# A change to a kernel

A Trainium2 kernel in Tile for eight cores. Each change is traced through the code before it is run; then its result is given, and at the end why.

## The inputs

From the reference program:

~~~python
D_MODEL = 1024
BATCH = 1
SEQ = 256
DEPTH = 1
D_CONV = D_MODEL // 2
CONV_WIDTH = 31
N_RNN_HEADS = 4
RNN_HEAD_DIM = 128
D_RNN = N_RNN_HEADS * RNN_HEAD_DIM
RNN_CHUNK = 64
N_ATT_HEADS = 8
D_LATENT = 128
ATT_HEAD_DIM = 64
D_ATT = N_ATT_HEADS * ATT_HEAD_DIM
N_IDX_HEADS = 4
IDX_HEAD_DIM = 64
TOPK_MAX = 256
Q_BLOCK = 128
N_BUCKETS = 32
MAX_EXACT = N_BUCKETS // 2
MAX_DISTANCE = 128
N_EXPERTS = 32
TOPK_EXPERTS = 4
D_EXPERT = 256
D_SHARED = 256
ROUTE_SCALE = 2.5
MOE_BLOCK = 128
N_BRANCH = 3
DEEPNORM_ALPHA = (2 * DEPTH) ** 0.25
DEEPNORM_BETA = (8 * DEPTH) ** -0.25
LN_EPS = 1e-5
SPLITS = (2 * D_CONV,
          D_RNN, D_RNN, D_RNN, D_RNN,
          N_ATT_HEADS * D_LATENT, D_LATENT,
          N_IDX_HEADS * IDX_HEAD_DIM, IDX_HEAD_DIM, N_IDX_HEADS,
          N_BRANCH * D_MODEL)
N_IN = sum(SPLITS)
kernel_name = "hybrid_conv_hgrn2_dsa_moe_deepnorm"
~~~

The reference program's inputs, by name, type and shape, before any split over the cores:

~~~text
x: bfloat16 [1, 256, 1024]
ln_in_g: bfloat16 [1024]
ln_in_b: bfloat16 [1024]
w_in: bfloat16 [1, 1024, 7620]
b_in: bfloat16 [1, 7620]
conv_dw: bfloat16 [1, 31, 512]
conv_b: bfloat16 [1, 512]
conv_ln_g: bfloat16 [1, 512]
conv_ln_b: bfloat16 [1, 512]
w_conv_proj: bfloat16 [1, 512, 1024]
hgrn_gamma: bfloat16 [1, 512]
hgrn_norm_g: bfloat16 [1, 512]
w_rnn_proj: bfloat16 [1, 512, 1024]
kv_norm_g: bfloat16 [1, 128]
w_uv: bfloat16 [1, 8, 128, 64]
w_att_proj: bfloat16 [1, 512, 1024]
rel_bias: bfloat16 [32, 8]
w_out: bfloat16 [1, 1024, 1024]
ln_mix_g: bfloat16 [1, 1024]
ln_mix_b: bfloat16 [1, 1024]
router_w: bfloat16 [1, 1024, 32]
router_b: bfloat16 [1, 32]
w_expert_gu: bfloat16 [1, 32, 1024, 512]
w_expert_dn: bfloat16 [1, 32, 256, 1024]
w_shared_gu: bfloat16 [1, 1024, 512]
w_shared_dn: bfloat16 [1, 256, 1024]
ln_ffn_g: bfloat16 [1, 1024]
ln_ffn_b: bfloat16 [1, 1024]
~~~

## The kernel

This version passes the check below. Parts that the changes do not touch are left out, as marked.

~~~python
import contextlib
import math
import numpy as np
import concourse.bass as bass
from concourse import mybir
F32 = mybir.dt.float32
F16 = mybir.dt.float16
BF = mybir.dt.bfloat16
AL = mybir.AluOpType
AF = mybir.ActivationFunctionType
AX = mybir.AxisListType
EPS = 1e-5
ALPHA = 2.0 ** 0.25
NEG = -1e30
def input_shard_spec():
    ax = ("core_a", "core_b", "hbm")
    return {
        "x": (None, ax, None),
        "w_expert_gu": (None, ax, None, None),
        "w_expert_dn": (None, ax, None, None),
        "rel_bias": (None, ax),
    }
def _bucket(n):
    nf = np.maximum(n, 1).astype(np.float32)
    large = 16 + (np.log(nf / np.float32(16)) / np.float32(math.log(8.0)) * 16).astype(np.int32)
    return np.where(n < 16, n, np.minimum(large, 31))
def kernel(tc, ins, outs):
    nc = tc.nc
    out = outs[0]
    V, S_, P_, T_ = nc.vector, nc.scalar, nc.gpsimd, nc.tensor
# ... lines 31 to 34 left out
    GR = [list(range(8))]
    TAGS = dict(l1n="ln", l2n="ln", l3n="ln", l1sq="lsq", l2sq="lsq", l3sq="lsq", z1="z", z2="z", m1="fT", m2_="th", pe="gmx", qa="qa", ol="qa",
# ... lines 37 to 78 left out
    NC = 18
# ... lines 80 to 103 left out
    d_row = nc.dram_tensor("d_row", [512], BF)
    with tc.sbuf_pool(name="sb", bufs=1) as sb, tc.psum_pool(name="pp", bufs=8) as pp:
        def ps(dt=F32):
            return pp.tile([128, 512 if dt == F32 else 1024], dt, name="ps", tag="ps")
        def t(name, shape, dt=F32):
            return sb.tile(shape, dt, name=name, tag=TAGS.get(name, name))
# ... lines 110 to 112 left out
        def ld(out, in_):
            i = nc.sync.dma_start(out=out, in_=in_)
            if gate[0] is not None:
                tc.add_manual_dep(i.ins, gate[0].ins.name, dep, reason="load window")
            return i
# ... lines 118 to 127 left out
        def gbload(j, n, f=ld):
            v = ins[n] if len(ins[n].shape) == 1 else ins[n][0]
            f(out=gb[:, j], in_=v.rearrange("(q c) -> q c", q=4))
# ... lines 131 to 140 left out
        def wload(name, off, n):
            w = t(name, [128, 8, n], BF)
            ld(out=w[:], in_=w_in[:, :, bass.ds(off, n)])
            return w
        lp(out=P64[26:34], in_=ins["conv_b"][0].rearrange("(r c) -> r c", c=64))
        lp(out=P64[0:2], in_=ins["kv_norm_g"][0].rearrange("(r c) -> r c", c=64))
        wix = t("wix", [128, 8, 452], BF); ld(out=wix[:], in_=w_in[:, :, 4096:4548])
        wrm = t("wrm", [1, 2]); S_.activation(wrm[:], one32[:, 0:2], AF.Tanh)
        I16 = Cb1[:, 0:128].bitcast(F16)
        rep = Cb1[0:4, 128:256]
# ... lines 151 to 163 left out
        def loads_1():
            wcv = t("wcv", [128, 8, 128], BF)
            ld(out=wcv[:, :, 0:64], in_=w_in[:, :, bass.ds(64 * pid, 64)])
            ld(out=wcv[:, :, 64:128], in_=w_in[:, :, bass.ds(512 + 64 * pid, 64)])
            waq = wload("waq", 3072 + 128 * pid, 128)
            return wcv, waq
        def loads_2():
            oth = 256 * pih + 64 - 64 * pid
            wvg = t("wvg", [128, 8, 192], BF)
            ld(out=wvg[:, :, 0:64], in_=w_in[:, :, bass.ds(2048 + 64 * pid, 64)])
            ld(out=wvg[:, :, 64:128], in_=w_in[:, :, bass.ds(2048 + oth, 64)])
            ld(out=wvg[:, :, 128:192], in_=w_in[:, :, bass.ds(2560 + 64 * pid, 64)])
            wuv = t("wuv", [128, 64], BF)
            ld(out=wuv[:], in_=ins["w_uv"][0, bass.ds(pid, 1)].rearrange("o p v -> (o p) v"))
            ld(out=Cb2[:], in_=d_cb2[:, :])
            return wvg, wuv
        def loads_3():
            wat = t("wat", [64, 8, 128], BF)
            ld(out=wat[:], in_=ins["w_att_proj"][0].rearrange("(r p) n -> p r n", p=64)[:, :, bass.ds(128 * pid, 128)])
            wo = t("wo", [128, 1024], BF)
            ld(out=wo[:], in_=ins["w_out"][0, bass.ds(128 * pid, 128), :])
            wr = t("wr", [128, 8, 32], BF)
            ld(out=wr[:], in_=ins["router_w"][0].rearrange("(k p) n -> p k n", p=128))
            rbb = t("rbb", [32, 32], BF)
            ld(out=rbb[:], in_=ins["router_b"][0:1, :].broadcast_to([32, 32]))
            return wat, wo, wr, rbb
# ... lines 190 to 193 left out
        def load_gu(e, js=(0, 1)):
            v = ins["w_expert_gu"][0, e].rearrange("(k p) n -> p k n", p=128)
            for j in js:
                ld(out=wgu[:, e, 4 * j:4 * j + 4], in_=v[:, 4 * j:4 * j + 4])
        def load_dn(e):
            ld(out=wdn[:, e], in_=ins["w_expert_dn"][0, e].rearrange("(k p) n -> p k n", p=128))
        def load_sh():
            v = ins["w_shared_gu"][0].rearrange("(k p) n -> p k n", p=128)
            ld(out=wsg[:, :, 0:32], in_=v[:, :, bass.ds(32 * pid, 32)])
            ld(out=wsg[:, :, 32:64], in_=v[:, :, bass.ds(256 + 32 * pid, 32)])
            ld(out=wsd[:], in_=ins["w_shared_dn"][0, bass.ds(32 * pid, 32), :])
# ... lines 205 to 216 left out
        part = sb.tile([128, 2, 2, 1024], F16, name="part", tag="part")
        mpart = sb.tile([128, 2, 1024], F16, name="mpart", tag="mpart")
# ... lines 219 to 222 left out
        with tc.collective(replica_groups=GR, shared_outs=[hTh[:], hTl[:], pk1[:], pkc[:], mkT[:], cst[:], crT[:], atT[:], zr[:], h2T[:], grv[:], fin[:], cnr[:]], sems=18) as cc:
            def ag(dst, src, pat, k):
                return cc.remote_dma_broadcast_einops(dst, src, remote_sem=cc.sems[k], repeat=pat)
            gbs = t("gbs", [128, 6, 256])
            def gbcast(j, keep=False):
                q = ps()
                for h in range(2):
                    T_.matmul(q[:, 256 * h:256 * h + 256], lhsT=rep, rhs=gb[:, 2 * j + h], start=True, stop=True)
                if keep:
                    return q[:].rearrange("p (a b) -> p a b", a=2)
                S_.copy(gbs[:, 2 * j:2 * j + 2].rearrange("p a b -> p (a b)"), q[:])
            def warm(n):
                q = ps()
                for _ in range(n):
                    T_.matmul(q[:, 0:256], lhsT=wz[:, 0:128], rhs=wz[:], start=True, stop=True)
            lnp = [None]
            def lnorm(x, j, nm, dst, ssum=None, gbp=None):
                st = t(nm + "st", [128, 3]); m2 = t(nm + "m2", [128, 4])
                if ssum is None:
                    V.tensor_reduce(out=st[:, 0:1], in_=x, axis=AX.X, op=AL.add)
                else:
                    st = ssum
                sqj = t(nm + "sq", [128, 256])
                if j:
                    P_.tensor_scalar(out=st[:, 2:3], in0=st[:, 0:1], scalar1=-1.0, scalar2=None, op0=AL.mult)
                V.scalar_tensor_tensor(out=sqj[:], in0=x, scalar=1.0, in1=x, op0=AL.mult, op1=AL.mult, accum_out=st[:, 1:2])
                if not j:
                    V.tensor_scalar(out=st[:, 2:3], in0=st[:, 0:1], scalar1=-1.0, scalar2=None, op0=AL.mult)
# ... lines 251 to 256 left out
                else:
                    gbp = gbs[:, 2 * j:2 * j + 2]
                V.tensor_scalar(out=m2[:, 2:3], in0=q[:, 0:1], scalar1=q[:, 2:3], scalar2=q[:, 1:2], op0=AL.mult, op1=AL.add)
                lnp[0] = P_.tensor_tensor(out=m2[:, 3:4], in0=m2[:, 2:3], in1=c_half[:, 0:1], op=AL.pow)
                n = t(nm + "n", [128, 256])
                V.scalar_tensor_tensor(out=n[:], in0=x, scalar=q[:, 0:1], in1=gbp[:, 0], op0=AL.subtract, op1=AL.mult)
                for d in dst:
                    V.scalar_tensor_tensor(out=d, in0=n[:], scalar=m2[:, 3:4], in1=gbp[:, 1], op0=AL.mult, op1=AL.add)
            sp_ = [None]
            def split(src, hi, lo):
                sp_[0] = S_.copy(hi, src)
                return V.tensor_tensor(out=lo, in0=src, in1=hi, op=AL.subtract)
# ... lines 269 to 284 left out
            with tc.manual_schedule(engines={mybir.EngineType.PE}):
# ... lines 286 to 289 left out
                with tc.issue_after(lnp[0].ins):
                    U = t("U", [128, 288], F16); P_.memset(U[:], 0.0)
                    PT = t("PT", [128, 3, 128]); P_.memset(PT[:], 0.0)
                    I32 = t("I32", [128, 128]); P_.tensor_copy(I32[:], I16)
                    MQ = [t(f"MQ{l}", [128, 128 >> l, 2], F16 if l > 2 else F32) for l in range(7)]
                    MK = [t(f"MK{l}", [128, 128 >> l, 2], F16 if l > 2 else F32) for l in range(7)]
# ... lines 296 to 300 left out
                def own(x, k):
                    return x[:, 32 * k:32 * k + 32]
                def hv(k, lo=False):
                    return (hTl if lo else hTh)[:, :, 32 * k:32 * k + 32]
                def projT(w, both=False):
                    q = ps()
                    xs = (False, True) if both else (False,)
                    n = 0
                    for lo in xs:
                        for k in range(8):
                            T_.matmul(q[:, 0:256], lhsT=w(k), rhs=hv(k, lo), start=(n == 0), stop=(n == 8 * len(xs) - 1)); n += 1
                    return q
# ... lines 313 to 315 left out
                def idx(o, c0, c1):
                    n = 0
                    for x in (hoh, hol):
                        for k in range(8):
                            T_.matmul(o, lhsT=wix[:, k, c0:c1], rhs=own(x, k), start=(n == 0), stop=(n == 15)); n += 1
# ... lines 321 to 325 left out
                for x in (hoh, hol):
                    for k in range(8):
                        T_.matmul(pk[0:68, 0:32], lhsT=wix[:, k, 384:452], rhs=own(x, k), start=(n == 0), stop=(n == 15)); n += 1
                bch = t("bch", [128, NC]); V.tensor_scalar(out=bch[:], in0=bcf[:], scalar1=0.5, scalar2=None, op0=AL.mult)
                k1 = t("k1", [128, 2, 32], F16); ck = t("ck", [128, 2, 32], F16)
                kif = t("kif", [128, 32])
                for o_ in (0, 64):
                    V.tensor_scalar(out=kif[o_:o_ + 64], in0=pk[0:64, 0:32], scalar1=bcf[0:64, 10:11], scalar2=None, op0=AL.add)
                V.tensor_copy(k1[:, 0], kif[:])
                k1i = V.tensor_tensor(out=k1[:, 1], in0=kif[:], in1=k1[:, 0], op=AL.subtract)
# ... lines 336 to 338 left out
                idx(pq[:, 32:64], 256, 384)
                with tc.issue_after(k1i.ins):
                    qif = t("qif", [64, 4, 32]); qi2 = t("qi2", [128, 128], F16)
                    for h in range(4):
                        r = slice(64 * (h % 2), 64 * (h % 2) + 64)
                        qfi = V.tensor_scalar(out=qif[:, h], in0=pq[r, 32 * (h // 2):32 * (h // 2) + 32], scalar1=bcf[r, 8 + h // 2:9 + h // 2], scalar2=None, op0=AL.add)
                        if h == 0:
                            gate[0] = qfi
# ... lines 347 to 350 left out
                for hf in range(2):
                    T_.matmul(q[64 * hf:64 * hf + 64, 0:16], lhsT=dws[:, hf], rhs=Cb1[0:16, 320:336], start=True, stop=True, tile_position=(0, 64 * hf))
                with tc.issue_after(sp_[0].ins):
                    dwT = t("dwT", [128, 16], BF); S_.copy(dwT[:], q[:, 0:16])
                    rrow = t("rrow", [1, 512], BF); S_.copy(rrow[:], qT5[0:1, :])
                dg = t("dg", [128, 16, 64], BF)
                P_.tensor_tensor(out=dg[:], in0=Cb1[:, 256:320].unsqueeze(1).broadcast_to([128, 16, 64]), in1=dwT[:].unsqueeze(2).broadcast_to([128, 16, 64]), op=AL.mult)
                with tc.issue_after(k1i.ins):
                    w4 = t("w4", [128, 128])
                    V.scalar_tensor_tensor(out=w4[64:68].rearrange("p (h t) -> p h t", h=4), in0=pk[64:68, 0:32].unsqueeze(1).broadcast_to([4, 4, 32]), scalar=bcf[64:68, 13:14], in1=Cf[64:68, 164:292].rearrange("p (h t) -> p h t", h=4), op0=AL.add, op1=AL.mult)
                pw = ps()
                T_.matmul(pw[:, 0:1], lhsT=w4[64:68], rhs=onef[64:68, 0:1], start=True, stop=True)
# ... lines 363 to 366 left out
                for j in range(2):
                    T_.matmul(q[64 * j:64 * j + 64, 0:4], lhsT=P64[:], rhs=pcs[0:35, NC * (2 + j) + 13:NC * (2 + j) + 17], start=True, stop=True, tile_position=(0, 64 * j))
                with tc.issue_after(qli.ins):
                    bcp = t("bcp", [128, 4]); V.tensor_copy(bcp[:], q[:, 0:4])
                with tc.issue_after(qli.ins):
                    bph = t("bph", [128, 4]); V.tensor_scalar(out=bph[:], in0=bcp[:], scalar1=0.5, scalar2=None, op0=AL.mult)
                    kvg = bcp[:, 1:2]
                    qsc = t("qsc", [128, 2]); V.tensor_scalar(out=qsc[:, 0:1], in0=kvg, scalar1=-128.0 ** -0.5, scalar2=None, op0=AL.mult)
                    V.tensor_tensor(out=qsc[:, 1:2], in0=qsc[:, 0:1], in1=bcf[:, 0:1], op=AL.mult)
                    V.tensor_scalar(out=cn[:], in0=pc, scalar1=bcf[:, 17:18], scalar2=None, op0=AL.add)
                warm(4)
                wrq = wload("wrq", 1024 + 128 * pih, 128)
# ... lines 379 to 382 left out
                HK = t("HK", [128, 256], BF)
# ... lines 384 to 396 left out
                for k in range(4, 8):
                    T_.matmul(pf[:, 0:256], lhsT=wrf[:, k], rhs=hv(k), start=(k == 0), stop=(k == 7))
                fT = t("fT", [128, 256]); th = t("th", [128, 256])
                pt32 = part[:].rearrange("p a b c -> p (a b c)").bitcast(F32).rearrange("p (l x) -> p l x", x=256)
                Qf, Kf = pt32[:, 0:4], pt32[:, 4:7]
# ... lines 402 to 404 left out
                T_.matmul(qr[0:32, 0:256], lhsT=Cf[:, 128:160], rhs=rl[:], start=True, stop=True)
                S_.activation(sqc[:], pc, AF.Square, bias=bcf[:, 17:18])
                prs = ps()
                T_.matmul(prs[0:32, 0:1], lhsT=sqc[:], rhs=onef[:, 0:1], start=True, stop=True)
                warm(2)
                S_.activation(th[:], pf[:, 0:256], AF.Tanh, bias=bch[:, 2:3], scale=0.5)
                pq_ = ps()
                for k in range(8):
                    T_.matmul(pq_[:, 0:256], lhsT=wrq[:, k], rhs=hv(k), start=(k == 0), stop=(k == 7))
                thv = th[:].rearrange("p (g b) -> p g b", b=2)
                S_.activation(Kf[:, 0], th[:], AF.Identity, bias=hlf[:, 0:1], scale=-0.5)
                S_.activation(MK[0][:, :, 0], thv[:, :, 1], AF.Identity, bias=hlf[:, 0:1], scale=0.5)
                S_.activation(MQ[0][:, :, 1], thv[:, :, 0], AF.Identity, bias=hlf[:, 0:1], scale=0.5)
                S_.activation(fT[:], th[:], AF.Identity, bias=hlf[:, 0:1], scale=0.5)
                pcv_ = projT(lambda k: wcv[:, k])
                sco = t("sco", [32, 256]); wk = [t("wkA", [32, 256]), t("wkB", [32, 256])]
                scoi = V.tensor_tensor(out=sco[:], in0=qr[0:32, 0:256], in1=cms, op=AL.add)
                cur = sco
                m8 = t("m8", [32, 8, 8])
                for j in range(8):
                    st_ = [V.max(m8[:, j], cur[:]), V.match_replace(out=wk[j % 2][:], in_to_replace=m8[:, j], in_values=cur[:], imm_value=-3e38)]
                    l = j
                    if 0 < l < 7:
                        a_ = MQ[l - 1][:, :, 1].rearrange("p (g b) -> p g b", b=2)
                        b_ = MK[l - 1][:, :, 0].rearrange("p (g b) -> p g b", b=2)
                        with tc.issue_after(st_[0].ins):
                            V.tensor_tensor(out=MQ[l][:, :, 1], in0=a_[:, :, 0], in1=b_[:, :, 0], op=AL.mult)
                        with tc.issue_after(st_[1].ins):
                            V.tensor_tensor(out=MK[l][:, :, 0], in0=a_[:, :, 1], in1=b_[:, :, 1], op=AL.mult)
                    if j == 0:
                        with tc.issue_after(st_[0].ins):
                            V.tensor_scalar(out=rv[0:32, 0, 0:1], in0=prs[0:32, 0:1], scalar1=1.0 / 128, scalar2=EPS, op0=AL.mult, op1=AL.add)
                            P_.tensor_tensor(out=rv[0:32, 0, 1:2], in0=rv[0:32, 0, 0:1], in1=c_half[0:32, 0:1], op=AL.pow)
                    if j == 2:
                        with tc.issue_after(st_[0].ins):
                            V.tensor_scalar(out=rv[0:32, 1], in0=I32[0:32, 0:32], scalar1=rv[0:32, 0, 1:2], scalar2=None, op0=AL.mult)
                            prb = ps()
# ... lines 442 to 445 left out
                    if j == 4:
                        with tc.issue_after(st_[0].ins):
                            cn2 = t("cn2", [128, 32])
                            V.tensor_tensor(out=ck[:, 0], in0=cn[:], in1=prb[:, 0:32], op=AL.mult)
# ... lines 450 to 458 left out
                mki = V.tensor_scalar(out=mk[:], in0=rl[0:32], scalar1=-NEG, scalar2=None, op0=AL.mult)
                S_.activation(Qf[:, 3], pq_[:, 0:256], AF.Identity, bias=bcf[:, 1:2])
                P_.tensor_tensor(out=Qf[:, 0], in0=Qf[:, 3], in1=fT[:], op=AL.mult)
                ths = []
                def gates(b, both=False):
                    q = projT(lambda k: wg[b][:, k], both)
                    g_ = t(f"gt{b}", [128, 256])
                    S_.activation(g_[:], q[:, 0:256], AF.Tanh, bias=bch[:, 3 + b:4 + b], scale=0.5)
                    ths.append(g_)
                def lev(x, l):
                    return (Qf if x else Kf)[:, l] if l < 3 else (Qh if x else Kh)[:, l - 3]
                cth = t("cth", [64, 256])
                S_.activation(cth[:], pcv_[64:128, 0:256], AF.Tanh, bias=bch[64:128, 7:8], scale=0.5)
                S_.activation(cth[:], cth[:], AF.Identity, bias=hlf[0:64, 1:2])
                cva = t("cva", [64, 256]); S_.activation(cva[:], pcv_[0:64, 0:256], AF.Identity, bias=bcf[0:64, 6:7])
                def levop(l, eng):
                    h = 1 << l
                    for x in (0, 1):
                        M = (MQ if x else MK)[l][:].rearrange("p g b -> p (g b)").unsqueeze(2).broadcast_to([128, 256 // h, h])
                        r = eng.tensor_tensor(out=lev(x, l + 1).rearrange("p (g x) -> p g x", x=h), in0=lev(x, l).rearrange("p (g x) -> p g x", x=h), in1=M, op=AL.mult)
                    return r
# ... lines 480 to 482 left out
                P_.tensor_tensor(out=U[64:128, 29:285], in0=cva[:], in1=cth[:], op=AL.mult)
                with tc.issue_after(mki.ins):
                    levop(3, V)
                qa = t("qa", [128, 256]); qah = t("qah", [128, 256], F16); qal = t("qal", [128, 256], F16)
                S_.activation(qa[:], pqa[:, 0:256], AF.Identity, scale=qsc[:, 0:1], bias=qsc[:, 1:2])
                S_.copy(qah[:], qa[:])
                P_.tensor_tensor(out=qal[:], in0=qa[:], in1=qah[:], op=AL.subtract)
                pvt = projT(lambda k: wvg[:, k, 0:128])
                vT = t("vT", [128, 256])
                vTi = S_.activation(vT[:], pvt[:, 0:256], AF.Identity, bias=bcf[:, 11:12])
                q = ps()
                for tt in range(2):
                    T_.transpose(q[:, 128 * tt:128 * tt + 128], vT[:, 128 * tt:128 * tt + 128], I32[:])
                v32 = t("v32", [128, 2, 128]); S_.copy(v32[:].rearrange("p a b -> p (a b)"), q[:, 0:256])
                w32 = t("w32", [128, 64]); wuh = t("wuh", [128, 2, 64], F16)
                with tc.issue_after(vTi.ins):
                    S_.activation(w32[:], wuv[:], AF.Copy, scale=kvg)
                    S_.copy(wuh[:, 0], w32[:])
                P_.tensor_tensor(out=wuh[:, 1], in0=w32[:], in1=wuh[:, 0], op=AL.subtract)
                pcv = ps()
                for tt in range(2):
                    for j in range(16):
                        T_.matmul(pcv[:, 64 * tt:64 * tt + 64], lhsT=U[:, 128 * tt + 2 * j:128 * tt + 2 * j + 128], rhs=dg[:, j], start=(j == 0), stop=False)
                    T_.matmul(pcv[:, 64 * tt:64 * tt + 64], lhsT=pcs[0:35, 4 * NC:4 * NC + 128], rhs=P64[:], start=False, stop=True)
                cvf = t("cvf", [128, 2, 64]); cs = t("cs", [128, 4]); cj = t("cj", [128, 64])
                for tt in range(2):
                    gate[0] = S_.activation(cvf[:, tt], pcv[:, 64 * tt:64 * tt + 64], AF.Copy, accum_out=cs[:, tt:tt + 1])
                    S_.activation(cj[:], pcv[:, 64 * tt:64 * tt + 64], AF.Square, accum_out=cs[:, 2 + tt:3 + tt])
                q = ps(BF)
                for s in range(2):
                    T_.transpose(q[:, 32 * s:32 * s + 32], mk[:, 128 * s:128 * s + 128], Cb2[0:32, 0:32])
                mkp = t("mkp", [128, 64], BF)
                mkpi = V.tensor_copy(mkp[:], q[:, 0:64])
                with tc.issue_after(mkpi.ins):
                    for l in range(4, 7):
                        levop(l, V)
                i3 = ag(mkT[:, 0], mkp[:, 0:32], "R p f -> S p R f", 3) + ag(mkT[:, 1], mkp[:, 32:64], "R p f -> S p R f", 3)
                i4 = ag(cst[:], cs[:], "R p f -> S p R f", 4)
                wg = [wload("wg0", 4548 + 128 * pid, 128)]
                wat, wo, wr, rbb = loads_3()
                load_gu(0, (1,))
                wg += [wload(f"wg{b}", 4548 + 1024 * b + 128 * pid, 128) for b in (1, 2)]
                for j, n in ((2, "ln_mix_g"), (3, "ln_mix_b"), (4, "ln_ffn_g"), (5, "ln_ffn_b")):
                    gbload(j, n)
                cc.wait_inc(cc.sems[17], i17, acquire=[pkc[:]])
                c2 = t("c2", [128, 2, 2, 128], F16)
                q = ps()
                for j in range(2):
                    for s in range(2):
                        for b in range(4):
                            T_.matmul(q[32 * b:32 * b + 32, 256 * j + 128 * s:256 * j + 128 * s + 128], lhsT=pkc[:, 4 * s + b, j, :], rhs=I16, start=True, stop=True, tile_position=(0, 32 * b))
                S_.copy(c2[:].rearrange("p a b c -> p (a b c)"), q[:])
                pls = [ps(), ps()]
                rng = [(slice(0, 128), 0, 4, 128), (slice(128, 384), 0, 8, 0)]
                for tt in range(2):
                    o, r0, r1, hk0 = rng[tt]
                    qs = slice(128 * tt, 128 * tt + 128)
                    pl = pls[tt]
                    T_.matmul(pl[:, o], lhsT=qah[:, qs], rhs=pkc[:, r0:r1, 0, :], start=True, stop=False)
                    T_.matmul(pl[:, o], lhsT=qal[:, qs], rhs=pkc[:, r0:r1, 0, :], start=False, stop=False)
                    T_.matmul(pl[:, o], lhsT=qah[:, qs], rhs=pkc[:, r0:r1, 1, :], start=False, stop=False)
                    T_.matmul(pl[:, o], lhsT=Cb2[:, 128:256], rhs=HK[:, hk0:256], start=False, stop=False)
                cc.wait_inc(cc.sems[3], i3, acquire=[mkT[:]])
                for tt in range(2):
                    o = rng[tt][0]
                    pl = pls[tt]
                    for s in range(1 + tt):
                        T_.matmul(pl[:, o.start + 128 * s:o.start + 128 * s + 128], lhsT=mkT[:, s, 4 * tt:4 * tt + 4, :].rearrange("p a b -> p (a b)"), rhs=Cb2[:, 0:128], start=False, stop=(s == tt))
                def mmg(o, kl_, ks, qs, ql_=None, **kw):
                    T_.matmul(o, lhsT=lev(0, kl_)[:, ks], rhs=(Qf[:, 3] if ql_ == "d" else lev(1, kl_))[:, qs], start=True, stop=True, **kw)
                pd = ps()
                for li, l in ((5, 0), (4, 0), (3, 1), (2, 2), (1, 3), (0, 4)):
                    for b in range(8):
                        tl_, bb = b // 4, b % 4
                        sl_ = slice(32 * b, 32 * b + 32)
                        mmg(pd[32 * bb:32 * bb + 32, 64 * li + 32 * tl_:64 * li + 32 * tl_ + 32], l, sl_, sl_, "d" if li == 5 else None, tile_position=(0, 32 * bb))
                mx = t("mx", [128, 6]); pe = t("pe", [128, 384]); pn = t("pn", [128, 384], F16)
                for tt in range(2):
                    o = rng[tt][0]
                    pl = pls[tt]
                    V.tensor_reduce(out=mx[:, tt:tt + 1], in_=pl[:, o], axis=AX.X, op=AL.min)
                    S_.activation(pe[:, o], pl[:, o], AF.Exp, bias=mx[:, tt:tt + 1], scale=-1.0, accum_out=mx[:, 2 + tt:3 + tt])
                    V.reciprocal(mx[:, 4 + tt:5 + tt], mx[:, 2 + tt:3 + tt])
                    pni = V.tensor_scalar(out=pn[:, o], in0=pe[:, o], scalar1=mx[:, 4 + tt:5 + tt], scalar2=None, op0=AL.mult)
                pb = ps()
                for tl_ in range(2):
                    o = 128 * tl_
                    mmg(pb[0:64, o + 64:o + 128], 6, slice(o, o + 64), slice(o + 64, o + 128), tile_position=(0, 0))
                    mmg(pb[0:32, o + 32:o + 64], 5, slice(o, o + 32), slice(o + 32, o + 64), tile_position=(0, 0))
                    mmg(pb[64:96, o + 96:o + 128], 5, slice(o + 64, o + 96), slice(o + 96, o + 128), tile_position=(0, 64))
                mmg(pb[:, 256:384], 7, slice(0, 128), slice(128, 256))
                gmx = t("gmx", [128, 384])
                V.tensor_tensor(out=gmx[:].rearrange("p (l a x) -> p l a x", l=6, a=2), in0=pd[:, 0:384].rearrange("p (l a x) -> p l a x", l=6, a=2), in1=Cb2[:, 320:512].rearrange("p (l x) -> p l x", l=6).unsqueeze(2).broadcast_to([128, 6, 2, 32]), op=AL.mult)
                gr = t("gr", [128, 2, 32])
                gri = V.tensor_reduce(out=gr[:], in_=gmx[:].rearrange("p (l x) -> p x l", l=6), axis=AX.X, op=AL.add)
                pbv = pb[:, 0:256].rearrange("p (a b) -> p a b", a=2)
                S_.copy(PT[0:64, 0:2, 64:128], pbv[0:64, :, 64:128])
                S_.copy(PT[0:32, 0:2, 32:64], pbv[0:32, :, 32:64])
                S_.copy(PT[64:96, 0:2, 96:128], pbv[64:96, :, 96:128])
                S_.copy(PT[:, 2], pb[:, 256:384])
                crp = t("crp", [128, 256], F16)
                pgt = ps()
                for k in range(4):
                    T_.matmul(pgt[0:64, 0:256], lhsT=wvg[:, k, 128:192], rhs=hv(k), start=(k == 0), stop=(k == 7))
                q = ps(F16)
                for j in range(3):
                    T_.transpose(q[:, 128 * j:128 * j + 128], pn[:, 128 * j:128 * j + 128], I16)
                for k in range(4, 8):
                    T_.matmul(pgt[0:64, 0:256], lhsT=wvg[:, k, 128:192], rhs=hv(k), start=(k == 0), stop=(k == 7))
                pT = t("pT", [128, 384], F16)
                pTi = S_.copy(pT[:], q[:, 0:384])
                pol = ps()
                for j in range(2):
                    T_.matmul(pol[:, 0:128], lhsT=c2[:, j, 0], rhs=pT[:, 0:128], start=(j == 0), stop=(j == 1))
                n = 0
                for j in range(2):
                    for s in range(2):
                        T_.matmul(pol[:, 128:256], lhsT=c2[:, j, s], rhs=pT[:, 128 + 128 * s:256 + 128 * s], start=(n == 0), stop=(n == 3)); n += 1
                olh = t("olh", [128, 256], F16); oll = t("oll", [128, 256], F16)
                with tc.issue_after(pTi.ins):
                    split(pol[:, 0:256], olh[:], oll[:])
                for bb in range(4):
                    with (contextlib.nullcontext() if bb > 1 else tc.issue_after(sp_[0].ins)):
                        ptc = (V.tensor_copy if bb > 1 else S_.copy)(PT[32 * bb:32 * bb + 32, 0:2, 32 * bb:32 * bb + 32], gr[32 * bb:32 * bb + 32])
                po = ps()
                T_.matmul(po[:, 0:128], lhsT=PT[:, 0], rhs=v32[:, 0], start=True, stop=True)
                T_.matmul(po[:, 128:256], lhsT=PT[:, 2], rhs=v32[:, 0], start=True, stop=False)
                T_.matmul(po[:, 128:256], lhsT=PT[:, 1], rhs=v32[:, 1], start=False, stop=True)
                cc.wait_inc(cc.sems[4], i4, acquire=[cst[:]])
                cm_ = t("cm_", [128, 12])
                V.tensor_reduce(out=cm_[:, 0:4], in_=cst[:].rearrange("p r f -> p f r"), axis=AX.X, op=AL.add)
                V.tensor_scalar(out=cm_[:, 0:4], in0=cm_[:, 0:4], scalar1=1.0 / 512, scalar2=None, op0=AL.mult)
                V.tensor_tensor(out=cm_[:, 4:6], in0=cm_[:, 0:2], in1=cm_[:, 0:2], op=AL.mult)
                cml = V.scalar_tensor_tensor(out=cm_[:, 6:8], in0=cm_[:, 2:4], scalar=EPS, in1=cm_[:, 4:6], op0=AL.add, op1=AL.subtract)
                cmi = P_.tensor_tensor(out=cm_[:, 8:10], in0=cm_[:, 6:8], in1=c_half[:, 0:2], op=AL.pow)
                cn_ = t("cn_", [128, 2, 64], F16)
                q = ps(F16)
                for tt in range(2):
                    with tc.issue_after(gri.ins):
                        V.tensor_scalar(out=cn_[:, tt], in0=cvf[:, tt], scalar1=cm_[:, tt:tt + 1], scalar2=cm_[:, 8 + tt:9 + tt], op0=AL.subtract, op1=AL.mult)
                    T_.transpose(q[0:64, 128 * tt:128 * tt + 128], cn_[:, tt], I16)
                pv = ps()
                T_.matmul(pv[0:64, 0:256], lhsT=wuh[:, 0], rhs=olh[:], start=True, stop=False)
                T_.matmul(pv[0:64, 0:256], lhsT=wuh[:, 1], rhs=olh[:], start=False, stop=False)
                T_.matmul(pv[0:64, 0:256], lhsT=wuh[:, 0], rhs=oll[:], start=False, stop=True)
                cth2 = t("cth2", [64, 256]); cy = t("cy", [64, 256])
                with tc.issue_after(ptc.ins):
                    S_.activation(cth2[:], q[0:64, 0:256], AF.Tanh, bias=bph[0:64, 3:4], scale=bph[0:64, 2:3])
                V.tensor_scalar(out=cy[:], in0=q[0:64, 0:256], scalar1=bph[0:64, 2:3], scalar2=bph[0:64, 3:4], op0=AL.mult, op1=AL.add)
                V.scalar_tensor_tensor(out=crp[0:64], in0=cth2[:], scalar=1.0, in1=cy[:], op0=AL.add, op1=AL.mult)
                gates(0)
                rs = t("rs", [128, 6])
                S_.activation(th[:, 0:128], po[:, 0:128], AF.Square, accum_out=rs[:, 0:1])
                S_.activation(th[:, 128:256], po[:, 128:256], AF.Square, accum_out=rs[:, 1:2])
                with tc.issue_after(cml.ins):
                    V.tensor_scalar(out=rs[:, 2:4], in0=rs[:, 0:2], scalar1=4.0 / 128, scalar2=4.0 * EPS, op0=AL.mult, op1=AL.add)
                P_.tensor_tensor(out=rs[:, 4:6], in0=rs[:, 2:4], in1=c_half[:, 0:2], op=AL.pow)
                ro = t("ro", [128, 2, 64], F16)
                for tt in range(2):
                    V.tensor_scalar(out=ro[:, tt], in0=po[:, 128 * tt:128 * tt + 64], scalar1=rs[:, 4 + tt:5 + tt], scalar2=None, op0=AL.mult)
                atp = t("atp", [64, 256], F16)
                S_.copy(atp[:], pv[0:64, 0:256])
                i6 = ag(atT[:], atp[:], "R p f -> S p R f", 6)
                gth = t("gth", [64, 256]); gg = t("gg", [64, 256])
                S_.activation(gth[:], pgt[0:64, 0:256], AF.Tanh, scale=0.5, bias=bch[0:64, 12:13])
                S_.activation(gg[:], gth[:], AF.Identity, scale=bcp[0:64, 0:1], bias=bcp[0:64, 0:1])
                q = ps(F16)
                for tt in range(2):
                    T_.transpose(q[0:64, 128 * tt:128 * tt + 128], ro[:, tt], I16)
                gate[0] = V.tensor_tensor(out=crp[64:128], in0=q[0:64, 0:256], in1=gg[:], op=AL.mult)
                i5 = ag(crT[:], crp[:], "R p f -> S p R f", 5)
                load_gu(1)
                load_gu(2, (0,))
                gates(1)
                gates(2)
                warm(8)
                gbcast(1)
                gbcast(2)
                cc.wait_inc(cc.sems[5], i5, acquire=[crT[:]])
                py0, py1 = ps(), ps()
                for r in range(8):
                    T_.matmul(py0[:, 0:256], lhsT=wcr[0:64, r], rhs=crT[0:64, r], start=(r == 0), stop=(r == 7))
                    T_.matmul(py1[:, 0:256], lhsT=wcr[64:128, r], rhs=crT[64:128, r], start=(r == 0), stop=(r == 7))
                mg = t("mg", [128, 256]); m1 = t("m1", [128, 256]); m2_ = t("m2_", [128, 256])
                V.scalar_tensor_tensor(out=mg[:], in0=ths[0][:], scalar=1.0, in1=py0[:, 0:256], op0=AL.add, op1=AL.mult)
                V.scalar_tensor_tensor(out=m1[:], in0=ths[1][:], scalar=1.0, in1=py1[:, 0:256], op0=AL.add, op1=AL.mult)
                V.tensor_tensor(out=mg[:], in0=mg[:], in1=m1[:], op=AL.add)
                cc.wait_inc(cc.sems[6], i6, acquire=[atT[:]])
                py2 = ps()
                for r in range(8):
                    T_.matmul(py2[:, 0:256], lhsT=wat[:, r], rhs=atT[:, r], start=(r == 0), stop=(r == 7))
                warm(5)
                mh = t("mh", [128, 256], F16)
                sv = "k (s p i) -> k i s p"
                sf = lambda x, i: x.rearrange(sv, s=8, i=2)[:, i]
                for i in range(2):
                    o = slice(128 * i, 128 * i + 128)
                    so = lambda x: x[:, o].rearrange("k (s p) -> k s p", s=8)
                    V.scalar_tensor_tensor(out=so(m2_), in0=sf(ths[2][:], i), scalar=1.0, in1=sf(py2[:, 0:256], i), op0=AL.add, op1=AL.mult)
                    V.tensor_tensor(out=so(mh), in0=sf(mg[:], i), in1=so(m2_), op=AL.add)
                for i in range(2):
                    for n in range(2):
                        q = ps()
                        sl2 = slice(512 * n, 512 * n + 512)
                        T_.matmul(q[:], lhsT=mh[:, 128 * i:128 * i + 128], rhs=wo[:, sl2], start=True, stop=True)
                        gate[0] = (V.tensor_copy if n else S_.copy)(part[:, 0, i, sl2], q[:])
                def a2a(dst, src, k):
                    inc = 0
                    for i in range(2):
                        inc += cc.remote_dma_broadcast_einops(dst[64 * i:64 * i + 64], src[:, i], remote_sem=cc.sems[k], rearrange="R (S p) (q c) -> S (q p) R c", sizes=dict(q=4, p=16))
                    return inc
                i7 = a2a(zr[:, 0], part[:, 0], 7)
                load_sh()
                load_gu(2, (1,))
                load_gu(3, (0,))
                warm(20)
                zs = ps()
                cc.wait_inc(cc.sems[7], i7, acquire=[zr[:, 0]])
                for r in range(8):
                    T_.matmul(zs[:, 0:256], lhsT=Cb2[:, 1024:1152].bitcast(F16), rhs=zr[:, 0, r], start=(r == 0), stop=(r == 7))
                warm(7)
                z1 = t("z1", [128, 256]); h2 = t("h2", [128, 256])
                rb5 = t("rb5", [32, 32])
                with tc.issue_after(gate[0].ins):
                    V.tensor_scalar(out=rb5[:], in0=rbb[:], scalar1=0.5, scalar2=None, op0=AL.add)
                zst = t("zst", [128, 3])
                V.scalar_tensor_tensor(out=z1[:], in0=ho[:], scalar=ALPHA, in1=zs[:, 0:256], op0=AL.mult, op1=AL.add, accum_out=zst[:, 0:1])
                h2rows = t("h2hi", [128, 256], F16)
                lnorm(z1[:], 1, "l2", (h2rows[:], h2[:]), zst)
                warm(16)
                h2h, h2l = own_T(h2[:], h2rows, "h2")
                i12 = 0
                for i in range(2):
                    i12 += cc.remote_dma_broadcast_einops(h2t[:, i], h2rows[64 * i:64 * i + 64], remote_sem=cc.sems[12], repeat="R (q p) c -> S (R p) (q c)", sizes=dict(q=4, p=16))
                i8 = ag(h2T[:], h2h, "R p f -> S p R f", 8)
                q = ps()
                n = 0
                for x in (h2h, h2l):
                    for k in range(8):
                        T_.matmul(q[0:32, 0:32], lhsT=own(x, k), rhs=wr[:, k], start=(n == 0), stop=(n == 15)); n += 1
                warm(12)
                sc = t("sc", [32, 6, 32]); r8 = t("r8", [32, 8]); rs2 = t("rs2", [32, 4])
                S_.activation(sc[:, 0], q[0:32, 0:32], AF.Tanh, scale=0.5)
                V.scalar_tensor_tensor(out=sc[:, 1], in0=sc[:, 0], scalar=0.5, in1=rb5[:], op0=AL.mult, op1=AL.add)
                S_.activation(sc[:, 3], sc[:, 0], AF.Identity, bias=hlf[0:32, 0:1], scale=0.5)
                V.max(r8[:], sc[:, 1])
                V.memset(r8[:, 4:8], -1e30)
                V.match_replace(out=sc[:, 2], in_to_replace=r8[:], in_values=sc[:, 1], imm_value=-3e38)
                V.scalar_tensor_tensor(out=sc[:, 4], in0=sc[:, 2], scalar=-1e38, in1=sc[:, 3], op0=AL.is_lt, op1=AL.mult, accum_out=rs2[:, 0:1])
                V.reciprocal(rs2[:, 1:2], rs2[:, 0:1])
                g16 = t("g16", [32, 32], F16)
                gate[0] = V.tensor_scalar(out=g16[:], in0=sc[:, 4], scalar1=rs2[:, 1:2], scalar2=1.25, op0=AL.mult, op1=AL.mult)
                i9 = 0
                for i in range(2):
                    i9 += cc.remote_dma_broadcast_einops(grv[:, i], g16[16 * i:16 * i + 16], remote_sem=cc.sems[9], rearrange="R p (S e) -> S (R p) e")
                load_gu(3, (1,))
                for e in range(4):
                    load_dn(e)
                cc.wait_inc(cc.sems[8], i8, acquire=[h2T[:]])
                def h2v(k):
                    return h2T[:, :, 32 * k:32 * k + 32]
                pa_ = ps()
                for k in range(8):
                    T_.matmul(pa_[0:32, 0:256], lhsT=wsg[:, k, 0:32], rhs=h2v(k), start=(k == 0), stop=(k == 7))
                U16 = Cb2[:, 704:832].bitcast(F16)
                O16 = Cb2[:, 832:960].bitcast(F16)
                iot = Cb2[:, 960:1024].bitcast(F16)
                cc.wait_inc(cc.sems[9], i9, acquire=[grv[:]])
                s01 = t("s01", [128, 2, 4], F16); pm = t("pm", [128, 8], F16)
                V.tensor_scalar(out=s01[:], in0=grv[:], scalar1=0.0, scalar2=None, op0=AL.is_gt)
                q = ps()
                T_.matmul(q[:, 0:4], lhsT=U16, rhs=s01[:, 0], start=True, stop=True)
                T_.matmul(q[:, 4:8], lhsT=U16, rhs=s01[:, 1], start=True, stop=False)
                T_.matmul(q[:, 4:8], lhsT=O16, rhs=s01[:, 0], start=False, stop=True)
                qc = ps()
                for i in range(2):
                    T_.matmul(qc[:, 0:4], lhsT=O16, rhs=s01[:, i], start=(i == 0), stop=(i == 1))
                V.scalar_tensor_tensor(out=pm[:], in0=s01[:].rearrange("p a b -> p (a b)"), scalar=-1024.0, in1=q[:, 0:8], op0=AL.mult, op1=AL.add)
                Sel = t("Sel", [128, 8, 64], F16); SelW = t("SelW", [128, 8, 64], F16)
                V.tensor_tensor(out=Sel[:], in0=iot.unsqueeze(1).broadcast_to([128, 8, 64]), in1=pm[:].unsqueeze(2).broadcast_to([128, 8, 64]), op=AL.is_equal)
                P_.tensor_tensor(out=SelW[:], in0=Sel[:], in1=grv[:].rearrange("p a b -> p (a b)").unsqueeze(2).broadcast_to([128, 8, 64]), op=AL.mult)
                for k in range(8):
                    T_.matmul(pa_[0:32, 256:512], lhsT=wsg[:, k, 32:64], rhs=h2v(k), start=(k == 0), stop=(k == 7))
                cnt = t("cnt", [128, 2]); cni = t("cni", [128, 1], mybir.dt.int32)
                V.tensor_reduce(out=cnt[:], in_=qc[:, 0:4].rearrange("p (a b) -> p a b", a=2), axis=AX.X, op=AL.max)
                i15 = ag(cnr[:], cnt[:], "R p f -> S p R f", 15)
                sht = t("sht", [32, 256]); hs16 = t("hs16", [32, 256], F16)
                S_.activation(sht[:], pa_[0:32, 0:256], AF.Tanh, scale=0.5)
                V.scalar_tensor_tensor(out=sht[:], in0=sht[:], scalar=1.0, in1=pa_[0:32, 0:256], op0=AL.add, op1=AL.mult)
                tov = "p (s i x) -> p i s x"
                for i in range(2):
                    V.scalar_tensor_tensor(out=hs16[:, 128 * i:128 * i + 128].rearrange("p (s x) -> p s x", s=8), in0=sht[:].rearrange(tov, s=8, i=2)[:, i], scalar=0.5, in1=pa_[0:32, 256:512].rearrange(tov, s=8, i=2)[:, i], op0=AL.mult, op1=AL.mult)
                cc.wait_inc(cc.sems[12], i12, acquire=[hTl[:]])
                xg = hTh
                for kk in range(4):
                    q = ps()
                    for j in range(2):
                        k = 2 * kk + j
                        for i in range(2):
                            T_.matmul(q[:, 256 * j:256 * j + 256], lhsT=h2t[:, i, 128 * k:128 * k + 128], rhs=Sel[:, 4 * i:4 * i + 4].rearrange("p a b -> p (a b)"), start=(i == 0), stop=(i == 1))
                    (V.tensor_copy if kk % 2 else S_.copy)(xg[:, 2 * kk:2 * kk + 2].rearrange("p a b -> p (a b)"), q[:])
                hid = t("hid", [128, 4, 2, 64], F16)
                for e in range(4):
# ... lines 786 to 789 left out
                    et = t(f"et{e % 2}", [128, 128]); ea = t(f"ea{e % 2}", [128, 128])
                    S_.activation(et[:], q[:, 0:128], AF.Tanh, scale=0.5)
                    V.scalar_tensor_tensor(out=ea[:], in0=et[:], scalar=1.0, in1=q[:, 0:128], op0=AL.add, op1=AL.mult)
                    V.tensor_tensor(out=hid[:, e].rearrange("p a b -> p (a b)"), in0=ea[:], in1=q[:, 128:256], op=AL.mult)
                SWT = t("SWT", [128, 2, 2, 128], F16)
# ... lines 795 to 824 left out
                z2 = t("z2", [128, 256]); yst = t("yst", [128, 3]); fo = t("fo", [128, 256], BF)
                V.scalar_tensor_tensor(out=z2[:], in0=h2[:], scalar=ALPHA, in1=ys[:, 0:256], op0=AL.mult, op1=AL.add, accum_out=yst[:, 0:1])
                lnorm(z2[:], 2, "l3", (fo[:],), yst)
                ov = out[0].rearrange("(r p i) c -> i r p c", r=8, i=2)
# ... lines 829 to 834 left out
                nmax = nc.values_load(cni[0:1, 0:1], min_val=0, max_val=256)
                with tc.If(nmax > 64):
                    ovg = t("ovg", [128, 8], F16)
                    V.scalar_tensor_tensor(out=ovg[:], in0=pm[:], scalar=64.0 - 1024.0, in1=grv[:].rearrange("p a b -> p (a b)"), op0=AL.is_ge, op1=AL.mult)
# ... lines 839 to 843 left out
                    for e in range(4):
# ... lines 845 to 848 left out
                        for f in range(2):
                            q = ps()
                            for j in range(2):
                                for k in range(8):
                                    T_.matmul(q[:, 256 * j:256 * j + 256], lhsT=wgu[:, e, k, 256 * j + 128 * f:256 * j + 128 * f + 128], rhs=h2v(k), start=(k == 0), stop=(k == 7))
                            S_.activation(ett[:], q[:, 0:256], AF.Tanh, scale=0.5)
                            V.scalar_tensor_tensor(out=ett[:], in0=ett[:], scalar=1.0, in1=q[:, 0:256], op0=AL.add, op1=AL.mult)
                            V.tensor_tensor(out=eaa[:], in0=ett[:], in1=q[:, 256:512], op=AL.mult)
                            for i in range(2):
# ... lines 858 to 868 left out
                    for r in range(8):
                        T_.matmul(q[:, 0:256], lhsT=I16, rhs=zr[:, 1, r], start=(r == 0), stop=(r == 7))
                    V.scalar_tensor_tensor(out=z2[:], in0=q[:, 0:256], scalar=1.0, in1=z2[:], op0=AL.mult, op1=AL.add, accum_out=yst[:, 0:1])
                    lnorm(z2[:], 2, "l3", (fo[:],), yst)
                    fin2 = hTh[:].rearrange("p (i r) x -> p i (r x)", i=2).bitcast(BF)
# ... lines 874 to 880 left out
~~~

## The check

Each version is built for the chip and then run in the instruction-level simulator with its race detector on. The run must end, and the outputs must be finite and agree with the reference within bounds. A version can fail by a data race, a semaphore race, a deadlock, NaN or inf, wrong values, a read of memory that it has not written, or a refusal by the build. The simulator fills memory that was never written with NaN and refuses most reads of bytes that still belong to an earlier tile. Tile gives a tile its slot at its first write; tiles of one tag take their slots in the order in which the code first writes them, while other ready work may be reordered; a deadlock over slots is found when the kernel is built.

## Change 1, to the kernel above

~~~diff
--- before.py
+++ after.py
@@ -625,15 +625,10 @@
                 T_.matmul(pv[0:64, 0:256], lhsT=wuh[:, 0], rhs=olh[:], start=True, stop=False)
                 T_.matmul(pv[0:64, 0:256], lhsT=wuh[:, 1], rhs=olh[:], start=False, stop=False)
                 T_.matmul(pv[0:64, 0:256], lhsT=wuh[:, 0], rhs=oll[:], start=False, stop=True)
-                cth2 = t("cth2", [64, 256]); cy = t("cy", [64, 256])
-                with tc.issue_after(ptc.ins):
-                    S_.activation(cth2[:], q[0:64, 0:256], AF.Tanh, bias=bph[0:64, 3:4], scale=bph[0:64, 2:3])
-                V.tensor_scalar(out=cy[:], in0=q[0:64, 0:256], scalar1=bph[0:64, 2:3], scalar2=bph[0:64, 3:4], op0=AL.mult, op1=AL.add)
-                V.scalar_tensor_tensor(out=crp[0:64], in0=cth2[:], scalar=1.0, in1=cy[:], op0=AL.add, op1=AL.mult)
                 gates(0)
                 rs = t("rs", [128, 6])
                 S_.activation(th[:, 0:128], po[:, 0:128], AF.Square, accum_out=rs[:, 0:1])
-                S_.activation(th[:, 128:256], po[:, 128:256], AF.Square, accum_out=rs[:, 1:2])
+                thi = S_.activation(th[:, 128:256], po[:, 128:256], AF.Square, accum_out=rs[:, 1:2])
                 with tc.issue_after(cml.ins):
                     V.tensor_scalar(out=rs[:, 2:4], in0=rs[:, 0:2], scalar1=4.0 / 128, scalar2=4.0 * EPS, op0=AL.mult, op1=AL.add)
                 P_.tensor_tensor(out=rs[:, 4:6], in0=rs[:, 2:4], in1=c_half[:, 0:2], op=AL.pow)
@@ -643,9 +638,10 @@
                 atp = t("atp", [64, 256], F16)
                 S_.copy(atp[:], pv[0:64, 0:256])
                 i6 = ag(atT[:], atp[:], "R p f -> S p R f", 6)
-                gth = t("gth", [64, 256]); gg = t("gg", [64, 256])
-                S_.activation(gth[:], pgt[0:64, 0:256], AF.Tanh, scale=0.5, bias=bch[0:64, 12:13])
-                S_.activation(gg[:], gth[:], AF.Identity, scale=bcp[0:64, 0:1], bias=bcp[0:64, 0:1])
+                with tc.issue_after(thi.ins):
+                    gth = t("gth", [64, 256]); gg = t("gg", [64, 256])
+                    S_.activation(gth[:], pgt[0:64, 0:256], AF.Tanh, scale=0.5, bias=bch[0:64, 12:13])
+                    S_.activation(gg[:], gth[:], AF.Identity, scale=bcp[0:64, 0:1], bias=bcp[0:64, 0:1])
                 q = ps(F16)
                 for tt in range(2):
                     T_.transpose(q[0:64, 128 * tt:128 * tt + 128], ro[:, tt], I16)
~~~

### Trace

1. The diff by hunk.
   - Hunk 1, first part: deletes `cth2`, `cy` and three statements: the ScalarE Tanh of `q[0:64, 0:256]`, the VectorE affine of the same PSUM bytes into `cy`, and the VectorE product into `crp[0:64]`. One `issue_after(ptc.ins)` block goes with them.
   - Hunk 1, second part: names the second Square activation `thi`. Operands stay the same.
   - Hunk 2: puts `gth`/`gg` and their two ScalarE activations inside `tc.issue_after(thi.ins)`. Shapes, tags and operands stay the same.
   - No semaphore number, slice or index is altered.

2. Was the deleted block moved elsewhere? Hunk 1 takes 15 lines to 10, and hunk 2 starts at 643 before and 638 after, an offset of exactly -5. No line is inserted between them, hunk 2 adds only the `with` line, and there is no third hunk. The block is gone, not moved.

3. Who reads `cth2` and `cy`? Only the deleted product. No printed later line uses either name, so no undefined name results. `ptc` is still assigned in the `for bb in range(4)` loop and merely goes unread.

4. The transposed `q` of `cn_`. `q = ps(F16)` is written by two transposes, `q[0:64, 0:128]` and `q[0:64, 128:256]`. Its readers were the Tanh and the affine. It now has none, and `q` is rebound at the next `q = ps(F16)` for `ro`. Could an unread PSUM tile hold its slot for ever? Tile's release depends on all accessors; here those are only the two transposes, so it comes sooner than before. No wait is lost.

5. The new ordering edge. `thi` is on ScalarE, and so are the two activations in the block, so each gets an edge to `thi`.
   - `thi` reads `po[:, 128:256]` and writes `th[:, 128:256]` and `rs[:, 1:2]`.
   - `po` is written by three matmuls needing `PT` and `v32`. `PT` comes from copies of `pb` and `gr`.
   - None of these needs `gth`, `gg` or `crp`. The edge points from later code to earlier code, so it closes no cycle through data.

6. Could the edge hold the bank of `pgt` too long? There are eight bufs under the tag `ps`.
   - From `pgt` on, first writes come in this order: `pgt`, `q` (pn), `pol`, `po`, `q` (cn_), `pv`, `gates(0)`'s `q`, `q` (ro).
   - `thi` needs only `po`, the fourth of these. The Tanh that frees `pgt` needs `thi` and `pgt`'s own matmuls, which stand before the pn transposes and `pol`.
   - By then `q` (pn) is freed by the `pT` copy, and `pol` by the split.
   - What ScalarE must do for `gth` therefore does not wait on any tile first written after `po`. No slot cycle appears in the printed lines.

7. Operands in hunk 2 are unchanged: `pgt[0:64, 0:256]` is a PSUM input, which ScalarE may read; `bch[0:64, 12:13]` and `bcp[0:64, 0:1]` are per-partition scalars. `gth` is written before `gg` reads it, on the same engine, with the dependency tracked by Tile. A NoSync edge adds order and removes no wait. This hunk closes without a fault.

8. The writers of `crp`. It is made by `crp = t("crp", [128, 256], F16)`: 128 partitions, 512 bytes each.
   - Before: `crp[0:64]` from the deleted `scalar_tensor_tensor`, and `crp[64:128]` from `gate[0] = V.tensor_tensor(out=crp[64:128], ...)`.
   - After: only `crp[64:128]`.
   - Does any left-out line write the lower half? Every line from the creation of `crp` to the broadcast is printed, and none names it other than these.
   - A write to partitions 64..127 does not touch 0..63, since an operand's partitions come from dim 0.

9. The readers of `crp`. `i5 = ag(crT[:], crp[:], "R p f -> S p R f", 5)` sends the full tile: all 128 partitions by 256 fp16. Source partitions 0..63 have no writer under this tile. The slot is given at the first write, now that of `crp[64:128]`, and the other half is whatever lay there. Whether `TAGS` gives `crp` a shared tag is partly left out. With a slot of its own the bytes may be fill NaN; with reused space they still belong to an earlier tile. Either way the read is of bytes this tile never wrote.

10. Does anything spare the lower half from use? `cc.wait_inc(cc.sems[5], i5, acquire=[crT[:]])` still completes: the count `i5` comes from the whole broadcast, independent of content. Then `T_.matmul(py0[:, 0:256], lhsT=wcr[0:64, r], rhs=crT[0:64, r], ...)` runs for r = 0, a middle r = 4 and r = 7, each reading partitions 0..63 as received from rank r. All eight blocks are bad, because every core runs the same code. `py0` enters `mg`, then `mh`, `part`, `z1` and onward to every output. Nothing masks it.

11. Could it end instead in plain wrong values? That would need finite leftover bytes accepted at the read. The check refuses another tile's bytes and fills untouched memory with NaN, so silent finite data is not the expected form. NaN in `py0` would be a consequence of the same read, met after the broadcast.

12. Remaining places. Semaphores 5 and 6 are still incremented and waited for in the same pairs. Loads after `gate[0]` still hang on the `crp[64:128]` multiply, which remains. Space does not grow.

13. Weighing: the scheduling hunk looks sound on the printed lines. The deletion leaves half of `crp` unwritten while the broadcast still sends all of it, on every core and every schedule. The forecast is a failure at the read of `crp[0:64]` by the broadcast on semaphore 5, as a read of memory never written; NaN downstream is the second form of the same fault.

Verdict before the run: it reads memory that it has not written, or goes out of bounds (chance of passing: 2 in 100).

### Result

The version read memory that it had not written, or went out of bounds.

~~~text
concourse.bass_interp.WorkerFailure: Worker process crashed during simulation: 1 (exit code 1), 2 (exit code 1), 3 (exit code 1), 4 (exit code 1), 5 (exit code 1), 6 (exit code 1), 7 (exit code 1), 8 (exit code 1)
Worker 1 raised RuntimeError: Attempt to read data for sbuf tensor crp_762 (id: 132) accessed memory that's partially uninitialized
(The other workers' errors are in this exception's `raised`, and on stderr.)
~~~

## Trying a fix

Steps 8 and 9 found this fault. Every worker crashed, and the text of worker 1 names sbuf tensor `crp_762` as partially uninitialized. Partitions 0 to 63 of `crp` need the deleted product back, with `cth2` and `cy`, before `q` is rebound; its old place keeps tag order.

~~~diff
--- before.py
+++ after.py
@@ -626,4 +626,9 @@
                 T_.matmul(pv[0:64, 0:256], lhsT=wuh[:, 1], rhs=olh[:], start=False, stop=False)
                 T_.matmul(pv[0:64, 0:256], lhsT=wuh[:, 0], rhs=oll[:], start=False, stop=True)
+                cth2 = t("cth2", [64, 256]); cy = t("cy", [64, 256])
+                with tc.issue_after(ptc.ins):
+                    S_.activation(cth2[:], q[0:64, 0:256], AF.Tanh, bias=bph[0:64, 3:4], scale=bph[0:64, 2:3])
+                V.tensor_scalar(out=cy[:], in0=q[0:64, 0:256], scalar1=bph[0:64, 2:3], scalar2=bph[0:64, 3:4], op0=AL.mult, op1=AL.add)
+                V.scalar_tensor_tensor(out=crp[0:64], in0=cth2[:], scalar=1.0, in1=cy[:], op0=AL.add, op1=AL.mult)
                 gates(0)
                 rs = t("rs", [128, 6])
~~~

Both halves of `crp` are written again before the broadcast on semaphore 5, and `q` there is still the transpose of `cn_`. The `thi` edge of the change stays. It holds the bank of `pgt` until the squares of `po` are done, but `po` is first written before any tile that could wait for that bank. A slot cycle through left-out tags is the remaining small risk. Chance of passing: 94 in 100.

The patched version passed the check.

The pass confirms that the missing writer of `crp[0:64]` was the fault. The patch cures it: the convolution product is computed again; the patched version was not run on a chip. It gives up the deletion, while the change's `thi` edge on `gth` and `gg` stays. The patched version differs from the kernel above only by that edge and the name `thi`, so its run tested the edge alone. By the printed lines the block could also stand after the `ro` loop, where `q` is still the transposed `cn_`; part of `TAGS` is left out.

## Why change 1 failed

The rule comes from the check and the message: for most reads, this broadcast's among them, bytes must be written before they are read. Before the change, the product into `crp[0:64]` and the multiply into `crp[64:128]` covered the tile, and the dependencies that Tile tracks put both ahead of the broadcast.

A chip would be harmed too, by the code: `wcr[0:64, r]` would multiply leftover bytes in `crT[0:64, r]` into `py0`, losing the convolution branch. Not run on a chip.

The trace in hindsight. The forecast was right. Step 8 decided it by listing the writers of `crp` before and after; step 9 tied the unwritten half to the full-tile broadcast, and step 2's offset of -5 ruled out a move. One step is false in a detail: step 6 puts all of `pgt`'s matmuls before the pn transposes, but the loop `for k in range(4, 8)` stands after them, though still before `pol`; its conclusion does not turn on this. The result settles step 9's doubt over which form the refusal takes: the tile's bytes were uninitialized, and the run stopped there before any NaN comparison. Step 9's `TAGS` remark rested on left-out lines but decided nothing. The clean finding on `thi` in steps 5 to 7 is consistent with the pass of the patched version, which keeps hunk 2 as it was.

To carry over. When a diff removes a block that fills one partition range of a tile, list the remaining writers range by range and compare them with every later whole-tile read, such as a broadcast of `crp[:]`; also check from the hunk offsets whether the block reappears elsewhere.
